# A change to a kernel

A Trainium2 kernel in Tile. Each change is traced through the code before it is run; then its result is given, and at the end why.

## The inputs

From the reference program:

~~~python
D_MODEL = 1024
BATCH = 1
SEQ = 512
DEPTH = 2
GRID_W = 64
CTX_LEN = 256
N_BRANCH = 4
BRANCH_W = D_MODEL // 2
CONV_W = 3
MLSTM_HEADS = 4
MLSTM_HD = BRANCH_W // MLSTM_HEADS
MLSTM_CHUNK = 64
POOL_WINDOWS = (2, 4, 8, 16)
POOL_GW = BRANCH_W // len(POOL_WINDOWS)
ATT_HEAD_DIM = 64
ATT_Q_HEADS = BRANCH_W // ATT_HEAD_DIM
ATT_KV_HEADS = 2
ATT_WINDOW = 128
ATT_BLOCK = 128
ROPE_BASE = 10000.0
SC_W = BRANCH_W
D_FF = 2816
EPS = 1e-6
SPLITS = (BRANCH_W, BRANCH_W, BRANCH_W, BRANCH_W, 4 * MLSTM_HEADS,
          BRANCH_W,
          ATT_Q_HEADS * ATT_HEAD_DIM, ATT_KV_HEADS * ATT_HEAD_DIM, ATT_KV_HEADS * ATT_HEAD_DIM,
          SC_W, SC_W, SC_W,
          N_BRANCH * D_MODEL)
IN_WIDTH = sum(SPLITS)
kernel_name = 'hybrid_mlstm_pool_swa_conv_diffusion_block'
_drawn_inputs = setup_inputs
def setup_inputs(seed: int = 0) -> dict:
    key = jax.random.key(seed)
    ks = jax.random.split(key, 20)
    D = D_MODEL
    nrm = lambda k, shape, s: jax.random.normal(k, shape, jnp.float32) * s
    x = nrm(ks[0], (BATCH, SEQ, D), 1.0)
    c = nrm(ks[1], (BATCH, D), 1.0)
    ctx = nrm(ks[2], (BATCH, CTX_LEN, D), 1.0)
    c_ctx = nrm(ks[3], (D,), 1.0)
    w_mod = nrm(ks[4], (DEPTH, D, 6 * D), 0.5 * D ** -0.5)
    b_mod = nrm(ks[5], (DEPTH, 6 * D), 0.01)
    norm_g = 1.0 + nrm(ks[6], (DEPTH, 4, D), 0.05)
    w_in = nrm(ks[7], (DEPTH, D, IN_WIDTH), D ** -0.5)
    mlstm_qk_conv = nrm(ks[8], (DEPTH, CONV_W, 2 * BRANCH_W), CONV_W ** -0.5)
    in_bias = nrm(ks[9], (DEPTH, 2, MLSTM_HEADS), 0.1)
    f_bias = jnp.linspace(3.0, 6.0, MLSTM_HEADS)[None, None] + nrm(ks[10], (DEPTH, 2, MLSTM_HEADS), 0.1)
    mlstm_gate_bias = jnp.concatenate([in_bias, f_bias], axis=1)
    pool_w = nrm(ks[11], (DEPTH, len(POOL_WINDOWS), POOL_GW, POOL_GW), POOL_GW ** -0.5)
    pool_scale = 1.0 + nrm(ks[12], (DEPTH, BRANCH_W), 0.05)
    attn_sink = nrm(ks[13], (DEPTH, ATT_Q_HEADS), 0.5)
    sconv_w = nrm(ks[14], (DEPTH, CONV_W, SC_W), CONV_W ** -0.5)
    w_branch = nrm(ks[15], (DEPTH, N_BRANCH, BRANCH_W, D), BRANCH_W ** -0.5)
    w_out = nrm(ks[16], (DEPTH, D, D), D ** -0.5)
    ffn_up = nrm(ks[17], (DEPTH, D, 2 * D_FF), D ** -0.5)
    ffn_conv = nrm(ks[18], (DEPTH, CONV_W, 2 * D_FF), CONV_W ** -0.5)
    ffn_down = nrm(ks[19], (DEPTH, D_FF, D), D_FF ** -0.5)
    return {'x': x, 'c': c, 'ctx': ctx, 'c_ctx': c_ctx, 'w_mod': w_mod, 'b_mod': b_mod, 'norm_g': norm_g,
            'w_in': w_in, 'mlstm_qk_conv': mlstm_qk_conv, 'mlstm_gate_bias': mlstm_gate_bias,
            'pool_w': pool_w, 'pool_scale': pool_scale, 'attn_sink': attn_sink, 'sconv_w': sconv_w,
            'w_branch': w_branch, 'w_out': w_out, 'ffn_up': ffn_up, 'ffn_conv': ffn_conv, 'ffn_down': ffn_down}
def setup_inputs(seed=0):
    import zlib
    import numpy as np
    out = dict(_drawn_inputs(seed))
    spreads = {}
    factors = {}
    for name, (base, spread) in spreads.items():
        noise = np.random.default_rng([zlib.crc32(name.encode()), seed]).standard_normal(out[name].shape)
        drawn = base * np.exp(spread * noise) if base else spread * noise
        out[name] = jnp.asarray(drawn.astype(out[name].dtype))
    for name, factor in factors.items():
        out[name] = (out[name] * factor).astype(out[name].dtype)
    return out
~~~

## The kernel

This version passes the check below. Parts that the changes do not touch are left out, as marked.

~~~python
import math
from itertools import cycle
from contextlib import ExitStack
import concourse.bass as bass
import concourse.tile as tile
from concourse import mybir
from concourse.bass import ds, ts
from concourse._compat import with_exitstack
F32 = mybir.dt.float32
F32R = mybir.dt.float32r
AF = mybir.ActivationFunctionType
ALU = mybir.AluOpType
AX = mybir.AxisListType
PSUM = bass.MemoryType.PSUM
P = 128
ARENA = 121 * 256
RATE_GATES = (1, 1.2)
RATE_MOD = 0.25
# ... lines 19 to 29 stand in the diff
TC = 256
T = 768
NT = 6
HM = 4
DFF = 2816
NF = DFF // P
EPS = 1e-6
O_Q, O_K, O_V, O_O, O_G, O_P = 0, 512, 1024, 1536, 2048, 2064
O_AQ, O_AK, O_AV = 2576, 3088, 3216
O_S9, O_S10, O_S11, O_BG = 3344, 3856, 4368, 4880
@with_exitstack
def block_kernel(
    ctx: ExitStack,
    tc: tile.TileContext,
    x,
    c,
    ctx_in,
    c_ctx,
    w_mod,
# ... lines 49 to 59 left out
    ffn_up,
    ffn_conv,
    ffn_down,
# ... lines 63 to 68 left out
):
    nc = tc.nc
    PE, ACT, DVE, POOL = nc.tensor, nc.scalar, nc.vector, nc.gpsimd
    uid = [0]
    def nm(s):
        uid[0] += 1
        return f"{s}_{uid[0]}"
# ... lines 76 to 79 left out
    class Arena:
# ... lines 81 to 84 left out
        def take(self, n, top=False):
            n = (n + 7) // 8 * 8
            if top:
# ... lines 88 to 90 left out
                off = f[0] + f[1]
                self.free = [f for f in self.free if f[1] > 0]
                return off, n
            best = None
            runs, i = [], 0
            while i < len(self.free):
# ... lines 97 to 99 left out
                runs.append((i, k, sum(f[1] for f in self.free[i : k + 1])))
                i = k + 1
            for i0, k0, run in runs:
                for i in range(i0, k0 + 1):
                    size, age = 0, 0
                    for k in range(i, k0 + 1):
                        size += self.free[k][1]
                        age = max(age, self.free[k][2])
                        if size >= n:
                            inside = self.free[i][0] > self.free[i0][0]
                            key = (inside, run > n, run, age)
# ... lines 111 to 116 left out
            off = self.free[i][0]
            end = off + n
            rest = [[max(f[0], end), f[0] + f[1] - max(f[0], end), f[2]] for f in self.free[i : k + 1]]
            self.free[i : k + 1] = [f for f in rest if f[1] > 0]
            return off, n
        def give(self, off, n):
            self.clock += 1
            self.free.append([off, n, self.clock])
            self.free.sort()
    class Pool:
        def __init__(self, top=False):
            self.tags = {}
            self.top = top
        def tile(self, shape, dt, tag, name=None, bufs=1):
            n = math.prod(shape[1:])
            slots = self.tags.setdefault(tag, [])
            if len(slots) < bufs:
                s = arena.take(n, self.top)
            else:
                s = slots.pop(0)
                assert s[1] >= n, tag
            slots.append(s)
            return at(name, shape, dt, arena.base + 4 * s[0])
        def place(self, tag):
            return arena.base + 4 * self.tags[tag][-1][0]
        def release(self, *tags):
            for tg in tags or list(self.tags):
                for s in self.tags.pop(tg):
                    arena.give(*s)
    RAW, WH = 5, 3
    words = 2 * KC * T + (RAW + WH) * 1024 + ARENA
# ... lines 148 to 150 left out
    def at(name, shape, dt, off):
        return nc.alloc_sbuf_tensor_at(nm(name), shape, dt, offset=off).ap()
    UH = at("UH", [P, KC, T], F32R, base)
    UL = at("UL", [P, KC, T], F32R, base + 4 * KC * T)
    ring = base + 8 * KC * T
    arena = Arena(ring + 4096 * (RAW + WH), ARENA)
    slots = {
        "raw": [ring + 4096 * i for i in range(RAW)],
        "wh": [ring + 4096 * (RAW + i) for i in range(WH)],
    }
    def slot(kind):
        s = slots[kind].pop(0)
        slots[kind].append(s)
        return s
    def more_slots(raw):
        for _ in range(raw):
            slots["raw"].append(arena.base + 4 * arena.take(1024)[0])
    class Lent:
        def __init__(self, **counts):
            self.got = []
            for kind, n in counts.items():
                for _ in range(n):
                    piece = arena.take(1024)
                    off = arena.base + 4 * piece[0]
                    slots[kind].append(off)
                    self.got.append((kind, off, piece))
        def back(self):
            for kind, off, piece in self.got:
                slots[kind].remove(off)
                arena.give(*piece)
    ps_ = {"mm": 2, "b2": 1, "b1": 2, "pool": tc.alloc_tile_pool(name="psum", bufs=1, space=PSUM)}
    def pst(tag, w):
        return ps_["pool"].tile([P, w], F32, tag=tag, name=nm(tag), bufs=ps_[tag])
    def mm():
        return pst("mm", 1024)
    def b2():
        return pst("b2", 1024)
    def b1():
        return pst("b1", 512)
    def small(tag, n, bufs):
        return perm.tile([P, n], F32, tag=tag, name=nm(tag), bufs=bufs)
    crow = t(perm, [16, P], "crow")
    nc.sync.dma_start(crow[0:8, :], c.rearrange("o (k q) -> (o k) q", q=P))
    nc.scalar.dma_start(crow[8:16, :], c_ctx.rearrange("(k q) -> k q", q=P))
    ident = t(perm, [P, P], "ident")
    nc.scalar.dma_start(ident, k_ident)
    mhalf = t(perm, [P, 1], "mhalf")
    POOL.memset(mhalf, -0.5)
    sel = t(perm, [P, 2, 2], "sel")
    POOL.memset(sel, 0.0)
    POOL.memset(sel[:, 0, 0:1], 1.0)
    POOL.memset(sel[:, 1, 1:2], 1.0)
    selr = t(perm, [P, 2, 2], "selr", F32R)
    ACT.copy(selr, sel)
    lnc = t(perm, [P, 1], "lnc")
    POOL.memset(lnc, -0.5 * math.log(P) - 2.0 * math.log(2.0))
    one = t(perm, [P, 1], "one")
    POOL.memset(one, 1.0)
# ... lines 209 to 212 left out
    cc = t(perm, [P, 2, KC], "cc")
    DVE.tensor_copy(cc.rearrange("p v k -> p (v k)"), cps[:, 0:16])
    cth = t(perm, [P, 2, KC], "cth")
    ACT.activation(cth, cc, AF.Tanh, scale=0.5)
    DVE.scalar_tensor_tensor(cth, cth, 1.0, cc, op0=ALU.add, op1=ALU.mult)
    sc = t(perm, [P, KC, 2], "sc")
# ... lines 219 to 223 left out
    rows_d = [tc.dram_tile([8, 1544], F32, name=f"rows{i}") for i in range(2)]
    def split(raw):
        raw, off = raw
        h = at("wh", [P, 1024], F32R, slot("wh"))
        lo = at("wl", [P, 1024], F32R, off)
        ACT.copy(h, raw)
        POOL.tensor_sub(lo, raw, h.bitcast(F32))
        return h, lo
    def load(src, k):
        off = slot("raw")
        raw = at("raw", [P, 1024], F32, off)
        nc.sync.dma_start(raw.rearrange("p (k c) -> p k c", k=k), src)
        return raw, off
    ahead = {}
    def wcols(l, w, col):
        if (l, col) in ahead and w.tensor.name == w_in.tensor.name:
            return ahead.pop((l, col))
        return split(load(w[:, col : col + P].rearrange("(k p) c -> p k c", p=P), KC))
    def umap(part, q):
        a, b = (0, TX) if part == 0 else (TX, T)
        return [(UL if q else UH)[:, k, a:b] for k in range(KC)]
    def spans(hx, hc, cut=TX):
        return ([(0, c0, c0 + cut) for c0 in range(0, TX, cut)] if hx else []) + ([(1, TX, T)] if hc else [])
    def proj_steps(ps, wh, wl, uh, ul, n, off, sps, stops=(), parts=1):
        passes = []
        for c in range(parts):
            ks = range(c * n // parts, (c + 1) * n // parts)
            passes += [(wh, (uh, ul)[q], i) for i in ks for q in range(2)] + [(wl, uh, i) for i in ks]
        for pi, (w, u, i) in enumerate(passes):
            lw = w[:, off(i) : off(i) + P]
            s, e = pi == 0, pi == 3 * n - 1
            for part, c0, c1 in sps:
                r = u[part][i][:, c0 - TX * part : c1 - TX * part]
# ... lines 257 to 262 left out
    def fm_steps(wts, ps, sps, stops=(), parts=1):
        u = [{sp[0]: umap(sp[0], q) for sp in sps} for q in range(2)]
        return proj_steps(ps, *wts, u[0], u[1], KC, lambda i: i * P, sps, stops, parts)
    def fm(l, w, col, hc, place=mm):
        wts = wcols(l, w, col)
        ps = place()
# ... lines 269 to 271 left out
    def fms(l, w, cols, cut, on, mid):
        wts = [wcols(l, w, col) for col, _ in cols]
        pss = [b2() if i == 2 else mm() for i in range(len(cols))]
        sps = spans(True, any(hc for _, hc in cols), cut)
        n = 0
        for i, sp in enumerate(sps):
# ... lines 278 to 280 left out
            for wt, ps, (col, hc) in zip(wts, pss, cols):
# ... lines 282 to 287 left out
        return pss
# ... lines 289 to 295 left out
        ps = b1()
# ... lines 297 to 313 left out
    halves = (slice(0, D // 2), slice(D // 2, D))
    mods = [perm.tile([P, 6, KC, 2], F32, tag="mod", name=nm("mod"), bufs=2) for _ in range(2)]
    def mod_finish(l, ch, row, md, ks=slice(0, KC)):
        pc = pcs[l][0]
        ps = b1()
        for k in range(KC)[ks]:
# ... lines 320 to 324 left out
        mc = mods[l][:, ch, ks]
        shape = [P, len(range(KC)[ks]), 2]
        DVE.tensor_tensor(
            mc,
            ps[:, 0:16].rearrange("p (k v) -> p k v", v=2)[:, ks],
            pc[:, ch * 8 : ch * 8 + 8][:, ks].unsqueeze(2).to_broadcast(shape),
            op=ALU.add,
        )
        if ch in (1, 4):
            g = pc[:, 48 + (0 if ch == 1 else 16) :][:, 0:8][:, ks]
            DVE.scalar_tensor_tensor(mc, mc, 1.0, g.unsqueeze(2).to_broadcast(shape), op0=ALU.add, op1=ALU.mult)
        elif ch in (2, 5):
            g = pc[:, 48 + (8 if ch == 2 else 24) :][:, 0:8]
            gc = md.tile([P, 2, KC], F32, tag="gc", name=nm("gc"), bufs=1)
            DVE.tensor_tensor(
                gc.rearrange("p v k -> p k v"), mc, g.unsqueeze(2).to_broadcast([P, KC, 2]), op=ALU.mult
# ... lines 341 to 345 left out
            nc.sync.dma_start(gdram[l, ch // 3].rearrange("v (k q) -> (v k) q", q=P), gr)
    def mod_dve(l, ch, md):
        vs = (0, 1) if (l == 0 or ch < 2) else (0,)
        row = []
        for hf in range(2):
            acc = {v: md.tile([P, 512], F32, tag=f"macc{v}", name=nm("macc"), bufs=1) for v in vs}
            for k2 in range(4):
                mr = md.tile([P, 2, 512], F32, tag="mraw", name=nm("mraw"), bufs=2)
                nc.sync.dma_start(
                    mr,
                    w_mod[l, k2 * 256 : (k2 + 1) * 256, ch * D + hf * 512 : ch * D + (hf + 1) * 512].rearrange(
                        "(k p) c -> p k c", p=P
                    ),
                )
                for kk in range(2):
                    k = 2 * k2 + kk
                    for v in vs:
                        if k == 0:
                            DVE.tensor_scalar(acc[v], mr[:, kk], sc[:, k, v : v + 1], None, op0=ALU.mult)
                        else:
                            DVE.scalar_tensor_tensor(
                                acc[v], mr[:, kk], sc[:, k, v : v + 1], acc[v], op0=ALU.mult, op1=ALU.add
                            )
                if k2 == 1:
                    yield
            ps = b1()
            hi = at("mh", [P, 2, 512], F32R, md.place("mraw"))
            for i, v in enumerate(vs):
                lo = at("ml", [P, 512], F32R, md.place(f"macc{v}"))
                ACT.copy(hi[:, v], acc[v])
                POOL.tensor_sub(lo, acc[v], hi[:, v].bitcast(F32))
                for m in (hi[:, v], lo):
                    PE.matmul(
                        ps[0:2, :],
                        lhsT=selr[:, v, :],
                        rhs=m,
                        start=i == 0 and m is not lo,
                        stop=i == len(vs) - 1 and m is lo,
                    )
            r = md.tile([2, 512], F32, tag="mrow", name=nm("mrow"), bufs=2)
            ACT.copy(r, ps[0:2, :])
            row.append(r)
            yield
        mod_finish(l, ch, row, md)
    def mod_load(tag, ch, hf, k2, md):
        mr = md.tile([P, 2, 512], F32, tag=tag, name=nm(tag), bufs=4)
        nc.sync.dma_start(
            mr,
            w_mod[0, k2 * 256 : (k2 + 1) * 256, ch * D + hf * 512 : ch * D + (hf + 1) * 512].rearrange(
# ... lines 395 to 398 left out
    def mod_row(ch, hf, ps, md):
        r = md.tile([2, 512], F32, tag=f"row{ch}", name=nm("mrow"), bufs=2)
        ACT.copy(r, ps[0:2, :])
        mod_finish(0, ch, {hf: r}, md, slice(4 * hf, 4 * hf + 4))
    def mod_first(ch, hf, md):
        acc = [md.tile([P, 512], F32, tag=f"macc{v}", name=nm("macc"), bufs=1) for v in range(2)]
        for k2 in range(4):
            mr = mod_load("mraw", ch, hf, k2, md)
# ... lines 407 to 416 left out
        ps = b1()
        for v in range(2):
            PE.matmul(ps[0:2, :], lhsT=sel[:, v, :], rhs=acc[v], start=v == 0, stop=v == 1)
        mod_row(ch, hf, ps, md)
        yield
    def mod_pe(ch, hf, md):
        ps = b1()
        for k2 in range(4):
            mr = mod_load("praw", ch, hf, k2, md)
            for kk in range(2):
                k = 2 * k2 + kk
                PE.matmul(ps[0:2, :], lhsT=sc[:, k, :], rhs=mr[:, kk], start=k == 0, stop=k == KC - 1)
            yield
        mod_row(ch, hf, ps, md)
    def square(np_, ss, src):
        sq = np_.tile([P, D // 2], F32, tag="sq", name=nm("sq"), bufs=2)
        ACT.activation(sq, src, AF.Square, scale=D**-0.5, accum_out=ss)
    def rstd(s0, s1):
        ms = small("ms", 1, 6)
        POOL.tensor_scalar(ms, s0, s1, EPS, op0=ALU.add, op1=ALU.add)
        r = small("rs", 1, 6)
        POOL.tensor_tensor(r, ms, mhalf, op=ALU.pow)
        return r
    def to_u(np_, l, which, j0, xns, ks=range(KC), inplace=None):
        part = 0 if j0 < 4 else 1
# ... lines 442 to 444 left out
        for k in ks:
# ... lines 446 to 448 left out
            src, uh, ul = ps[:, 0:n], UH[:, k, o : o + n], UL[:, k, o : o + n]
            if inplace is None:
                tt = np_.tile([P, n], F32, tag="tt", name=nm("tt"), bufs=3)
            else:
                tt = inplace[:, j0 : j0 + len(xns), k * P : (k + 1) * P]
                src, uh, ul = (z.rearrange("p (j t) -> p j t", t=P) for z in (src, uh, ul))
            ACT.activation(tt, src, AF.Identity, scale=a[:, k, part : part + 1], bias=b[:, k, part : part + 1])
# ... lines 456 to 458 left out
    def gains(np_, l, which, hc):
        gs = []
        for part in range(2 if hc else 1):
            g = np_.tile([P, D], F32, tag=f"gt{part}", name=nm("gt"), bufs=1)
            nc.sync.dma_start(g, gdram[l, which, part].partition_broadcast(P))
            gs.append(g)
        return gs
    def residual(np_, gs, j, y, src, v, dst, last):
        xr = np_.tile([P, D], F32, tag="xr", name=nm("xr"), bufs=2)
        nc.sync.dma_start(xr, src)
# ... lines 469 to 483 left out
    def dwconv(dst, src, w, hc):
        n = T if hc else TX
        ACT.activation(dst[:, 0:n], src[:, 0:n], AF.Copy, scale=w[1])
        for a, b in ((0, TX),) + (((TX, T),) if hc else ()):
            DVE.scalar_tensor_tensor(
                dst[:, a + 1 : b], src[:, a : b - 1], w[0], dst[:, a + 1 : b], op0=ALU.mult, op1=ALU.add
            )
            DVE.scalar_tensor_tensor(
                dst[:, a : b - 1], src[:, a + 1 : b], w[2], dst[:, a : b - 1], op0=ALU.mult, op1=ALU.add
            )
    def gate_prep(l, gp, cols):
        graw = t(gp, [P, KC, 16], "graw")
        nc.sync.dma_start(graw, w_in[l][:, O_G : O_G + 16].rearrange("(k p) c -> p k c", p=P))
        gh = t(gp, [P, KC, 100], "gh", F32R)
        gl = t(gp, [P, KC, 100], "gl", F32R)
        POOL.memset(gh.bitcast(F32), 0.0)
        POOL.memset(gl.bitcast(F32), 0.0)
        brow = t(gp, [1, 100], "brow")
        POOL.memset(brow, 0.0)
        ones = t(gp, [1, 256], "ones")
        POOL.memset(ones, 1.0)
        for i, q in enumerate((0, 2, 1, 3)):
            s = graw[:, :, 4 * q : 4 * q + 4]
            ACT.copy(gh[:, :, 32 * i : 32 * i + 4], s)
            DVE.tensor_sub(gl[:, :, 32 * i : 32 * i + 4], s, gh[:, :, 32 * i : 32 * i + 4].bitcast(F32))
            nc.sync.dma_start(brow[:, 32 * i : 32 * i + 4], gate_bias[l, q : q + 1, :])
        ps = mm()
        for c0 in range(0, T, 256):
            PE.matmul(ps[0:100, c0 : c0 + 256], lhsT=brow, rhs=ones, start=True, stop=False)
            for pi, (w, u) in enumerate(((gh, UH), (gh, UL), (gl, UH))):
                for k in range(KC):
                    PE.matmul(
# ... lines 516 to 519 left out
                        stop=pi == 2 and k == KC - 1,
# ... lines 521 to 525 left out
        for dst, p0 in ((ig, 0), (lf, 64)):
            POOL.memset(dst, 0.0)
# ... lines 528 to 534 left out
        DVE.scalar_tensor_tensor(lf, lf, 0.0, t1, op0=ALU.min, op1=ALU.subtract)
        m = row("m")
        DVE.tensor_tensor_scan(m, lf, ig, 0.0, op0=ALU.add, op1=ALU.max)
        keep = row("t1")
        POOL.memset(keep, 1.0)
        POOL.memset(keep[:, 0:T:P], 0.0)
        b = row("b")
        DVE.tensor_tensor_scan(b, keep, lf, 0.0, op0=ALU.mult, op1=ALU.add)
# ... lines 543 to 546 left out
        mp = row("mp", NT)
        POOL.memset(mp[:, 0:1], 0.0)
        DVE.tensor_copy(mp[:, 1:NT], m[:, P - 1 : T - 1 : P])
        stg = row("stg", 1544)
        dcy = row("dcy", 8)
        POOL.memset(dcy, 0.0)
        DVE.tensor_tensor(dcy[:, 0:NT], rr[:, P - 1 : T : P], mp, op=ALU.add)
        ACT.activation(stg[:, 1536:1544], dcy, AF.Exp)
        def natural(dst, src, fn):
            fn(dst[0:4, TX:T], src[0:4, 0:TC], lnc[0:4])
            fn(dst[0:4, 0:TX], src[0:4, TC:T], lnc[0:4])
            fn(dst[32:36, 0:T][:, ::-1], src[32:36, 0:T], lnc[32:36])
        POOL.memset(stg[:, 0:1536], 0.0)
# ... lines 560 to 562 left out
        DVE.tensor_tensor(v3(t2), v3(rr), mp.unsqueeze(2).to_broadcast([R, NT, P]), op=ALU.add)
# ... lines 564 to 567 left out
        for i in range(3):
            n_ = row(f"nat{i}")
            POOL.memset(n_, 0.0)
            nat.append(n_)
        natural(nat[0], cs, lambda o, i, b: DVE.tensor_scalar(o, i, b, None, op0=ALU.add))
        t3 = row("lf")
        DVE.tensor_tensor(
            v3(t3), v3(cs), rr[:, P - 1 : T : P].unsqueeze(2).to_broadcast([R, NT, P]), op=ALU.add
# ... lines 576 to 579 left out
        ps = mm()
# ... lines 581 to 596 left out
    def attention(l, ap, pools, kept, ys, pc, sk, mid):
        hc = l == 0
        rope, mask, kh, kl, vv = kept
        def roped(ps, hcx):
            n = T if hcx else TX
            q = ap.tile([P, T], F32, tag="qraw", name=nm("qraw"), bufs=2)
            ACT.copy(q[:, 0:n], ps[:, 0:n])
# ... lines 604 to 612 left out
        for g in range(2):
            s = slice(64 * g, 64 * g + 64)
            o = slice(64 - 64 * g, 128 - 64 * g)
            ACT.copy(kh[g][s, :], k[s, :])
            ACT.copy(kh[g][o, :], k[s, :])
# ... lines 618 to 620 left out
        ACT.copy(v, psv[:, 0:T])
        for j0, n in ((0, 4), (4, 2)):
# ... lines 623 to 625 left out
            src = pv[:, 0 : n * P].rearrange("p (j g c) -> p j g c", g=2, c=64)
            ACT.copy(vv[:, j0 : j0 + n, :, 0:64], src)
            DVE.tensor_sub(vv[:, j0 : j0 + n, :, 64:128], src, vv[:, j0 : j0 + n, :, 0:64].bitcast(F32))
# ... lines 629 to 631 left out
        for jq in range(4):
            q = roped(psq.pop() if psq else fm(l, w_in[l], O_AQ + jq * P, hc), hc)
            n = T if hc else TX
            X = bp.tile([P, 2, T], F32R, tag="X", name=nm("X"), bufs=2)
            for hd in range(2):
                s = slice(64 * hd, 64 * hd + 64)
                o = slice(64 - 64 * hd, 128 - 64 * hd)
                ACT.copy(X[s, hd, 0:n], q[s, 0:n])
# ... lines 640 to 642 left out
            for i in range(6 if hc else 4):
# ... lines 644 to 684 left out
                def finish(i=i, jq=jq, g=g, kts=kts, pt=pt):
# ... lines 686 to 697 left out
                    for k0 in range(0, len(kts), 2):
# ... lines 699 to 710 left out
                        ACT.copy(ph[:, 0:nn], tp[:, 0:nn])
# ... lines 712 to 717 left out
                    lo = bp.tile([64, 256], F32, tag="avl", name=nm("avl"), bufs=1)
                    ACT.copy(lo, av[64:128, 0:256])
                    yr = bp.tile([P, P], F32, tag="yr", name=nm("yr"), bufs=2)
                    for hd in range(2):
                        DVE.tensor_add(
                            yr[64 * hd : 64 * hd + 64, :], av[0:64, hd * P : (hd + 1) * P], lo[:, hd * P : (hd + 1) * P]
                        )
                    part, o = (0, i * P) if i < 4 else (1, (i - 4) * P)
                    yh, yl = ys[part][0][jq], ys[part][1][jq]
                    ACT.copy(yh[:, o : o + P], yr)
# ... lines 728 to 731 left out
    def mlstm_head(l, h, cols, pc, ml, ct, hml):
# ... lines 733 to 735 left out
        def conv_silu(col, f, tag, c):
            w = T if c else TX
            ps = fm(l, w_in[l], col, c)
            cv = ct.tile([P, T], F32, tag="ct", name=nm("cv"), bufs=2)
            dwconv(cv, ps, [pc[:, 80 + 8 * i + f :][:, 0:1] for i in range(3)], c)
            th = ct.tile([P, T], F32, tag="ct", name=nm("th"), bufs=2)
            ACT.activation(th[:, 0:w], cv[:, 0:w], AF.Tanh, scale=0.5)
            o = ml.tile([P, T], F32, tag=tag, name=nm(tag), bufs=1)
            DVE.scalar_tensor_tensor(o[:, 0:w], th[:, 0:w], 1.0, cv[:, 0:w], op0=ALU.add, op1=ALU.mult)
# ... lines 745 to 748 left out
        ps = fm(l, w_in[l], O_V + h * P, True)
        vs = ct.tile([P, T], F32, tag="ct", name=nm("vs"), bufs=2)
        ACT.copy(vs, ps[:, 0:T])
        v1 = ml.tile([P, NT, 130], F32, tag="v1", name=nm("v1"), bufs=1)
        POOL.memset(v1[:, :, 128:129], 1.0)
# ... lines 754 to 771 left out
        for d in range(2):
# ... lines 773 to 778 left out
            POOL.affine_select(
# ... lines 780 to 787 left out
            E.append(e)
# ... lines 789 to 806 left out
        for d in range(2):
# ... lines 808 to 811 left out
            for a in range(2):
# ... lines 813 to 816 left out
                for i, j in enumerate(js):
# ... lines 818 to 830 left out
                    C.append(cn)
            qs = ml.tile([P, T], F32, tag="qs", name=nm("qs"), bufs=1)
            POOL.tensor_mul(qs[:, 0:n], q2[:, 0:n], ib[:, 0:n])
# ... lines 834 to 842 left out
            for a in range(2):
# ... lines 844 to 853 left out
                rb_ = d2.unsqueeze(2).to_broadcast([P, nj, P])
# ... lines 855 to 863 left out
        ps = fm(l, w_in[l], O_O + h * P, hc)
# ... lines 865 to 871 left out
    def new_ys(yp, hc):
        return [
            [[yp.tile([P, w], F32R, tag=f"y{q}{part}", name=nm("ys"), bufs=4) for _ in range(4)] for q in range(2)]
            if (part == 0 or hc)
            else None
            for part, w in ((0, TX), (1, TC))
        ]
    def put_ys(ys, f, src, hc):
        for part, (a, b) in enumerate(((0, TX), (TX, T))):
            if part == 1 and not hc:
                continue
            h, lo = ys[part][0][f], ys[part][1][f]
            ACT.copy(h, src[:, a:b])
            DVE.tensor_sub(lo, src[:, a:b], h.bitcast(F32))
# ... lines 886 to 902 left out
    def merge(l, nb, ys, acc, ct, first, kept):
# ... lines 904 to 907 left out
        for f in range(8):
# ... lines 909 to 914 left out
            if ff == 0:
                bw = split(
                    load(w_branch[l, nb, :, f * P : (f + 2) * P].rearrange("(k p) c -> p k c", p=P), 4)
# ... lines 918 to 920 left out
            if first:
# ... lines 922 to 926 left out
    def sconv_branch(l, ys, pc, ct):
        hc = l == 0
        n = T if hc else TX
        for f in range(4):
            pss = []
            for o in (O_S10, O_S11, O_S9):
                ps = fm(l, w_in[l], o + f * P, hc)
                if o == O_S10:
                    z = ct.tile([P, T], F32, tag="pd", name=nm("z"))
                    ACT.copy(z[:, 0:n], ps[:, 0:n])
                elif o == O_S11:
                    DVE.tensor_mul(z[:, 0:n], ps[:, 0:n], z[:, 0:n])
                    cv = ct.tile([P, T], F32, tag="sa", name=nm("zc"))
                    dwconv(cv, z, [pc[:, 104 + 4 * i + f :][:, 0:1] for i in range(3)], hc)
                else:
                    DVE.tensor_mul(cv[:, 0:n], ps[:, 0:n], cv[:, 0:n])
                    put_ys(ys, f, cv, hc)
                yield
    def pool_branch(l, ys, pc, ct):
# ... lines 946 to 948 left out
        for g in range(4):
            ps = fm(l, w_in[l], O_P + g * P, hc)
            pd = ct.tile([P, WD], F32, tag="pd", name=nm("pd"))
            POOL.memset(pd[:, 0:16], 0.0)
            POOL.memset(pd[:, 528:544], 0.0)
            ACT.copy(pd[:, 16:528], ps[:, 0:TX])
            if hc:
                POOL.memset(pd[:, 800:816], 0.0)
                ACT.copy(pd[:, 544:800], ps[:, TX:T])
# ... lines 958 to 982 left out
            last = ending
            yield
        last()
        yield
    def run(*gens):
        live = [[g, r, 0.0] for g, r in gens]
        while live:
            for g in list(live):
                g[2] += g[1]
                while g[2] >= 1:
                    g[2] -= 1
                    try:
                        next(g[0])
                    except StopIteration:
                        live.remove(g)
                        break
    def seq(*gens):
        for g in gens:
            yield from g
# ... lines 1002 to 1018 stand in the diff
            "21": (UH[:, 4:8, 0:HT], UL[:, 4:8, 0:HT]),
            "22": (UH[:, 4:8, HT:T], UL[:, 4:8, HT:T]),
        }
        blocks = lambda j, k0: Y[:, j, k0 * P : (k0 + 4) * P].rearrange("p (k t) -> p k t", t=P)
        ths, tls, tfs = [], [], []
        for i in range(4):
            ths.append(t(tp, [P, 4, HT], f"th{i}", F32R))
# ... lines 1026 to 1031 stand in the diff
            DVE.tensor_sub(t1, blocks(j + 3, 0), blocks(j, 0))
            DVE.tensor_sub(t2, blocks(j + 3, 4), t1)
            DVE.tensor_sub(t4, blocks(j, 4), t2)
            DVE.tensor_sub(t3, blocks(j + 3, 4), blocks(j + 3, 0))
        for i in (1, 0, 2, 3):
# ... lines 1037 to 1051 stand in the diff
                PE.matmul(
                    ps,
                    lhsT=w[r][:, o + k * P : o + (k + 1) * P],
                    rhs=B[b][q][:, k],
                    start=start and i == 0,
                    stop=stop and i == 11,
                    skip_group_check=True,
# ... lines 1059 to 1083 stand in the diff
                pend.pop()()
            product(a, w1, 512, "21", True, True)
            DVE.tensor_add(gx[:, 0:HT], a, p1)
            product(b, w12, 512, "T2", False, True)
            ACT.copy(u1, b)
            product(c, w12, 0, "T1", True, True)
            product(b, w34, 0, "T3", False, True)
            ACT.copy(u2, b)
            DVE.tensor_add(vx[:, HT:T], c, u2)
            def rest():
                product(b, w22, 0, "T4", False, True)
                ACT.copy(vx[:, 0:HT], b)
                product(c, w34, 512, "22", False, True)
# ... lines 1097 to 1118 stand in the diff
        def down(ps, f, w, a, i):
            for pi, (q, r) in enumerate(((0, 0), (0, 1), (1, 0))):
                for h in halves:
                    PE.matmul(
                        ps[:, h],
                        lhsT=a[q][:, i * P : (i + 1) * P],
                        rhs=w[r][:, h],
                        start=pi == 0 and f == 0,
                        stop=pi == 2 and f == NF - 1,
                    )
        def finish(j, ps):
            v = yb.tile([P, D], F32, tag="y", name=nm("y"), bufs=4)
            residual(np_, gs, j, ps, x1d[j * P : (j + 1) * P, :], v, x2d[j * P : (j + 1) * P, :], False)
            return v
        state = {}
        def sweeps():
            done = []
            u = iter(())
            for s in range(2):
                pss = [mm(), mm(), b2()]
                last = NF - LAST_DOWN if s else NF
                for f in range(last):
                    w, a = factors(s, f)
                    for i in range(3):
                        down(pss[i], f, w, a, i)
                        if f > 3:
                            next(u, None)
                    yield
                if s == 0:
                    done = [finish(j, pss[j]) for j in range(3)]
                    u = to_u(np_, 1, 0, 0, done[0:2])
                else:
                    list(u)
                    fs = [(f, *factors(s, f)) for f in range(last, NF)]
                    for i in range(3):
                        for f, w, a in fs:
                            down(pss[i], f, w, a, i)
                        if i == 2:
                            list(u)
                        done.append(finish(3 + i, pss[i]))
                        if i == 0:
                            u = to_u(np_, 1, 0, 2, done[2:4])
# ... lines 1161 to 1168 stand in the diff
            yield from late
            np_.release()
            yb.release()
        return ending(state["late"])
    def make_rows():
        def rows(wr, w, k, bufs, eng=POOL):
            raw, _ = load(w[k * P : (k + 1) * P, :].unsqueeze(1), 1)
            h = wr.tile([P, 1024], F32R, tag="wrh", name=nm("wrh"), bufs=bufs)
            lo = wr.tile([P, 1024], F32R, tag="wrl", name=nm("wrl"), bufs=bufs)
            ACT.copy(h, raw)
            eng.tensor_sub(lo, raw, h.bitcast(F32))
            return h, lo
        return rows
    def xsrc(l, j):
        if l == 0:
            return x[0, j * P : (j + 1) * P, :] if j < 4 else ctx_in[0, (j - 4) * P : (j - 3) * P, :]
        return x2d[j * P : (j + 1) * P, :]
    n0 = Pool()
    xts = []
    def load_x(j):
        xt = n0.tile([P, D], F32, tag="x0" if j < 4 else "x1", name=nm("x0"), bufs=4)
        xts.append(xt)
        if j < 4:
            nc.sync.dma_start(xt, xsrc(0, j))
    def first(j):
# ... lines 1194 to 1202 left out
    def firsts():
        for j in range(4):
            yield
            load_x(j)
            first(j)
# ... lines 1208 to 1212 left out
    for hf in range(2):
        run((mod_first(1, hf, n0), 1), (mod_pe(0, hf, n0), 1), (firsts() if hf == 0 else iter(()), 1))
        list(to_u(n0, 0, 0, 0, xts[0:4], range(4 * hf, 4 * hf + 4)))
    n0.release(*[tg for tg in n0.tags if tg not in ("x1", "sq", "tt")])
    def late():
# ... lines 1218 to 1220 left out
        for j in (4, 5):
            first(j)
# ... lines 1223 to 1228 left out
    for l in range(2):
        if l == 1:
            more_slots(raw=2)
# ... lines 1232 to 1235 left out
        yp = Pool(l == 0)
        cols = t(yp, [P, 2, 324], "cols")
        ys = new_ys(yp, hc)
        ap = Pool()
        kept = att_prep(l, ap)
        gp = Pool()
# ... lines 1242 to 1249 left out
        bp = Pool()
        pools.append(bp)
        side = [(gates, RATE_GATES[l])]
        if l == 0:
            side.append((seq(*[mod_dve(0, ch, bp) for ch in (2, 4, 3, 5)]), RATE_MOD))
        run((att, 1), *side)
        bp.release()
        ap.release()
        mg = Pool()
        acc = [t(mg, [P, n], f"acc{f}") for f in range(8)]
        for tg in ("pd", "sa", "sb"):
            t(mg, [P, 816], tg)
        hml = [t(mg, [P, n], f"hml{f}") for f in range(4)]
        ml = Pool()
# ... lines 1264 to 1271 left out
        mp = Pool()
        y4 = []
        def heads():
# ... lines 1275 to 1277 left out
            y4.extend(new_ys(mp, hc))
# ... lines 1279 to 1281 left out
        run((heads(), 1), (fills(), 1))
        yp.release()
        mg.release("ct", "pd", "sa", "sb", "pw", *[f"hml{f}" for f in range(4)])
        wr = Pool()
        rows = make_rows()
        fc = conv_params(l)
        ws = []
        for k, _ in enumerate(merge(l, 0, y4, acc, mg, False, True)):
            if k < 6:
                ws.append(rows(wr, w_out[l], k, KC, DVE))
        mg.release("th")
        mp.release()
        ws += [rows(wr, w_out[l], k, KC) for k in range(len(ws), KC)]
        if not hc:
            UH, UL = (at("U1", [P, KC, TX], F32R, base + 4 * KC * TX * i) for i in range(2))
            arena.give(-(RAW + WH) * 1024 - 2 * KC * TC, 2 * KC * TC)
# ... lines 1298 to 1304 left out
        yb = Pool()
# ... lines 1306 to 1310 left out
        np_ = Pool()
        gs = gains(np_, l, 0, hc)
        late = iter(())
        for j in range(njs):
            ps = mm() if j % 3 < 2 else b2()
            for k in range(KC):
                for pi, (m_, q) in enumerate(((UH, 0), (UH, 1), (UL, 0))):
                    for h in halves:
                        PE.matmul(
                            ps[:, h],
                            lhsT=m_[:, k, j * P : (j + 1) * P],
                            rhs=ws[k][q][:, h],
                            start=pi == 0 and k == 0,
                            stop=pi == 2 and k == KC - 1,
# ... lines 1325 to 1330 left out
        wr.release()
        wr = Pool()
        fp = Pool()
        if hc:
            pcs[1] = params(1, nc.sync)
            late = fast_ffn(fc, Y, late, yb, np_, wr, fp)
            continue
        more_slots(raw=4)
        ring = cycle((mm, mm, b2))
        pss = []
        def up_pair(f):
            cv = []
            cols = [q * DFF + f * P for q in range(2)]
            if f == 0:
                cols = [(col, hc) for col in cols + [P]]
                pss.extend(fms(l, ffn_up[l], cols, 256, 3 if hc else 0, late))
                np_.release()
            for q in range(2):
                ps = pss.pop(0) if pss else fm(l, ffn_up[l], cols[q], hc, lambda: next(ring)())
                cvt = fp.tile([P, T], F32, tag="cv", name=nm("fcv"), bufs=3)
                dwconv(cvt, ps, [fc[:, 44 * i + 22 * q + f :][:, 0:1] for i in range(3)], hc)
                cv.append(cvt)
            ACT.activation(cv[0][:, 0:n], cv[0][:, 0:n], AF.Silu)
            DVE.tensor_mul(cv[1][:, 0:n], cv[0][:, 0:n], cv[1][:, 0:n])
            ah = wr.tile([P, n], F32R, tag="ah", name=nm("ah"), bufs=5)
            al = wr.tile([P, n], F32R, tag="al", name=nm("al"), bufs=5)
            ACT.copy(ah, cv[1][:, 0:n])
            DVE.tensor_sub(al, cv[1][:, 0:n], ah.bitcast(F32))
            return ah, al
        def down(av, ws, j, ps, i0, i1, hs=(halves,)):
            for hh in hs:
                for i in range(i0, i1):
                    for pi, (q, r) in enumerate(((0, 0), (0, 1), (1, 0))):
                        for h in hh:
                            PE.matmul(
                                ps[:, h],
                                lhsT=av[i][q][:, j * P : (j + 1) * P],
                                rhs=ws[i][r][:, h],
                                start=pi == 0 and i == 0,
# ... lines 1370 to 1383 stand in the diff
                if hi == NF:
                    break
                for j in range(njs):
                    ps = next(ring)()
                    down(pairs[lo:hi], ws, j, ps, 0, hi - lo)
                    if g == 0:
                        ACT.copy(y[j], ps)
                    else:
                        DVE.tensor_add(y[j], ps, y[j])
                yield
            ffn.last = (pairs[lo:hi], ws)
        run((ffn(), 1))
        fp.release()
        np_ = Pool()
        av, ws = ffn.last
# ... lines 1399 to 1410 stand in the diff
                down(av, ws, j, pss[j], 0, len(av), [halves[0:1], halves[1:2]] if end else [halves])
            if j % 2 == 0:
                list(late)
            for h in halves if end else [slice(0, D)]:
                DVE.tensor_add(y[j][:, h], pss[j][:, h], y[j][:, h])
            residual(np_, gs, j, y[j], x1d[j * P : (j + 1) * P, :], y[j], out[0, j * P : (j + 1) * P, :], True)
        np_.release()
        yb.release()
        wr.release()
    ps_["pool"].release()
    perm.release()
_INS = [
    "x",
    "c",
    "ctx",
    "c_ctx",
    "w_mod",
    "b_mod",
    "norm_g",
# ... lines 1430 to 1438 left out
    "ffn_up",
    "ffn_conv",
    "ffn_down",
# ... lines 1442 to 1470 left out
def kernel(**inputs):
# ... lines 1472 to 1478 left out
    src = [(f"in_{n}_dram", inputs[n]) for n in _INS] + list(_constants().items())
    for name, a in src:
        a = _np.ascontiguousarray(a)
        arrays[name] = a
        args.append(nc.dram_tensor(name, a.shape, _mybir.dt.from_np(a.dtype), kind="ExternalInput").ap())
    for i, (shape, dtype) in enumerate(_OUTS):
        dt = _mybir.dt.from_np(_np.dtype(dtype))
        args.append(nc.dram_tensor(f"out_{i}_dram", shape, dt, kind="ExternalOutput").ap())
# ... lines 1487 to 1491 left out
~~~

## The check

Each version is built for the chip and then run in the instruction-level simulator with its race detector on. The run must end, and the outputs must be finite and agree with the reference within bounds. A version can fail by a data race, a semaphore race, a deadlock, NaN or inf, wrong values, a read of memory that it has not written, or a refusal by the build. The simulator fills memory that was never written with NaN and refuses most reads of bytes that still belong to an earlier tile. Tile gives a tile its slot at its first write; tiles of one tag take their slots in the order in which the code first writes them, while other ready work may be reordered; a deadlock over slots is found when the kernel is built.

## Change 1, to the kernel above

~~~diff
--- before.py
+++ after.py
@@ -19,11 +19,10 @@
 FIRST_GATES = (9, 18)
 GATE_STOPS = (8, 16)
 KV_CUT = (512, 256)
-EDGES = ((0, 3, 6, 9, 12, 15, 17, 22), (0, 4, 8, 12, 15, 18, 22))
-DOWN_ROWS = (5, 4)
-DOWN_AHEAD = (2, 1)
+EDGES = (0, 4, 8, 12, 15, 18, 22)
+DOWN_ROWS = 4
+DOWN_AHEAD = 1
 LAST_DOWN = 4
-RATE_MOD1 = 0.6
 D = 1024
 KC = 8
 TX = 512
@@ -1002,17 +1001,43 @@
     a_d = tc.dram_tile([NF, P, T], F32, name="a_d")
     HT = T // 2
     def fast_ffn(fc, Y, late, yb, np_, wr, fp):
-        rows = make_rows()
+        mp = Pool()
         def conv_act(f, gps, vps):
-            cg = fp.tile([P, T], F32, tag="cg", name=nm("cg"), bufs=2)
+            cg = fp.tile([P, T], F32, tag="cg", name=nm("cg"), bufs=1)
             dwconv(cg, gps, [fc[:, 44 * i + f :][:, 0:1] for i in range(3)], True)
-            cv = fp.tile([P, T], F32, tag="cv", name=nm("cv"), bufs=3)
+            cv = fp.tile([P, T], F32, tag="cv", name=nm("cv"), bufs=2)
             dwconv(cv, vps, [fc[:, 44 * i + 22 + f :][:, 0:1] for i in range(3)], True)
             ACT.activation(cg, cg, AF.Silu)
             DVE.tensor_mul(cv, cg, cv)
             nc.sync.dma_start(a_d[f], cv)
+        def part(src, off, n=1024):
+            h = at("wh", [P, n], F32R, slot("wh"))
+            lo = at("wl", [P, n], F32R, off)
+            ACT.copy(h, src)
+            POOL.tensor_sub(lo, src, h.bitcast(F32))
+            return h, lo
+        def prepare(f):
+            r1, o1 = load(ffn_up[0][:, f * P : (f + 1) * P].rearrange("(k p) c -> p k c", p=P), KC)
+            r2, o2 = load(ffn_up[0][:, DFF + f * P : DFF + (f + 1) * P].rearrange("(k p) c -> p k c", p=P), KC)
+            os12, os34 = slot("raw"), slot("raw")
+            s12 = at("s12", [P, 1024], F32, os12)
+            s34 = at("s34", [P, 1024], F32, os34)
+            lo, hi = slice(0, 512), slice(512, 1024)
+            DVE.tensor_add(s12[:, lo], r2[:, lo], r2[:, hi])
+            DVE.tensor_sub(s12[:, hi], s12[:, lo], r1[:, lo])
+            DVE.tensor_sub(s34[:, lo], r1[:, lo], r2[:, lo])
+            DVE.tensor_sub(s34[:, hi], r1[:, hi], s12[:, hi])
+            w1 = part(r1, o1)
+            w12 = part(s12, os12)
+            w34 = part(s34, os34)
+            return w1, w12, w34, part(r2[:, hi], o2 + 2048, 512)
+        def outs():
+            return [fp.tile([P, T], F32, tag=tg, name=nm(tg), bufs=2) for tg in ("gx", "vx")]
         pss = fms(0, ffn_up[0], [(0, True), (DFF, True)], 256, 2, late)
         np_.release()
+        first = outs()
+        for o, ps in zip(first, pss):
+            ACT.copy(o, ps[:, 0:T])
         tp = Pool()
         B = {
             "11": (UH[:, 0:4, 0:HT], UL[:, 0:4, 0:HT]),
@@ -1026,6 +1051,7 @@
             tf = t(tp, [P, 4, HT], f"tl{i}")
             tfs.append(tf)
             tls.append(at("tl", [P, 4, HT], F32R, tp.place(f"tl{i}")))
+        ready = prepare(1)
         for j in range(3):
             sl = slice(j * P, (j + 1) * P)
             t1, t2, t3, t4 = (tf[:, :, sl] for tf in tfs)
@@ -1037,15 +1063,9 @@
             ACT.copy(ths[i], tfs[i])
             (DVE, POOL)[i % 2].tensor_sub(tls[i], tfs[i], ths[i].bitcast(F32))
             B[f"T{i + 1}"] = (ths[i], tls[i])
-        conv_act(0, *pss)
+        conv_act(0, *first)
         yb.release()
-        lent = Lent(raw=4, wh=4)
-        def part(src, off, n=1024):
-            h = at("wh", [P, n], F32R, slot("wh"))
-            lo = at("wl", [P, n], F32R, off)
-            ACT.copy(h, src)
-            POOL.tensor_sub(lo, src, h.bitcast(F32))
-            return h, lo
+        lent = Lent(raw=3, wh=4)
         def product(ps, w, o, b, start, stop):
             passes = [(0, q, k) for k in range(4) for q in range(2)] + [(1, 0, k) for k in range(4)]
             for i, (r, q, k) in enumerate(passes):
@@ -1059,25 +1079,12 @@
                 )
         cs = b2()
         pend = []
-        def pair(f):
-            r1, o1 = load(ffn_up[0][:, f * P : (f + 1) * P].rearrange("(k p) c -> p k c", p=P), KC)
-            r2, o2 = load(ffn_up[0][:, DFF + f * P : DFF + (f + 1) * P].rearrange("(k p) c -> p k c", p=P), KC)
-            os12, os34 = slot("raw"), slot("raw")
-            s12 = at("s12", [P, 1024], F32, os12)
-            s34 = at("s34", [P, 1024], F32, os34)
-            lo, hi = slice(0, 512), slice(512, 1024)
-            DVE.tensor_add(s12[:, lo], r2[:, lo], r2[:, hi])
-            DVE.tensor_sub(s12[:, hi], s12[:, lo], r1[:, lo])
-            DVE.tensor_sub(s34[:, lo], r1[:, lo], r2[:, lo])
-            DVE.tensor_sub(s34[:, hi], r1[:, hi], s12[:, hi])
-            w1 = part(r1, o1)
-            w12 = part(s12, os12)
-            w34 = part(s34, os34)
-            w22 = part(r2[:, hi], o2 + 2048, 512)
+        def pair(f, weights):
+            w1, w12, w34, w22 = weights
             X = mm()
             a, b, c = X[:, 0:HT], X[:, 512 : 512 + HT], cs[:, 512 * (f % 2) :][:, 0:HT]
-            p1, u1, u2 = (fp.tile([P, HT], F32, tag=tg, name=nm(tg), bufs=2) for tg in ("p1", "u1", "u2"))
-            gx, vx = (fp.tile([P, T], F32, tag=tg, name=nm(tg), bufs=2) for tg in ("gx", "vx"))
+            p1, u1, u2 = (fp.tile([P, HT], F32, tag=tg, name=nm(tg), bufs=1) for tg in ("p1", "u1", "u2"))
+            gx, vx = outs()
             product(b, w1, 0, "11", True, True)
             ACT.copy(p1, b)
             if pend:
@@ -1097,22 +1104,25 @@
                 DVE.tensor_add(gx[:, HT:T], c, u1)
                 conv_act(f, gx, vx)
             pend.append(rest)
-        for f in range(1, NF):
-            pair(f)
-        pend.pop()()
-        lent.back()
+        def ups():
+            pair(1, ready)
+            yield
+            for f in range(2, NF):
+                pair(f, prepare(f))
+                yield
+            pend.pop()()
+        run((ups(), 1), (seq(*[mod_dve(1, ch, mp) for ch in (1, 0)]), 0.4))
         tp.release()
         fp.release()
-        mp = Pool()
         np_ = Pool()
         yb = Pool()
         gs = gains(np_, 0, 1, True)
         def factors(s, f):
-            w = rows(wr, ffn_down[0], f, DOWN_ROWS[0])
+            w = split(load(ffn_down[0][f * P : (f + 1) * P, :].unsqueeze(1), 1))
             af = wr.tile([P, HT], F32, tag="af", name=nm("af"), bufs=3)
             nc.sync.dma_start(af, a_d[f, :, s * HT : (s + 1) * HT])
-            ah = wr.tile([P, HT], F32R, tag="ah", name=nm("ah"), bufs=DOWN_ROWS[0])
-            al = wr.tile([P, HT], F32R, tag="al", name=nm("al"), bufs=DOWN_ROWS[0])
+            ah = wr.tile([P, HT], F32R, tag="ah", name=nm("ah"), bufs=5)
+            al = wr.tile([P, HT], F32R, tag="al", name=nm("al"), bufs=5)
             ACT.copy(ah, af)
             DVE.tensor_sub(al, af, ah.bitcast(F32))
             return w, (ah, al)
@@ -1161,8 +1171,9 @@
                         elif i == 2:
                             u = to_u(np_, 1, 0, 4, done[4:6])
                     state["late"] = u
-        run((sweeps(), 1), (seq(*[mod_dve(1, ch, mp) for ch in (1, 0, 2, 4, 3, 5)]), RATE_MOD1))
+        run((sweeps(), 1), (seq(*[mod_dve(1, ch, mp) for ch in (2, 4, 3, 5)]), 0.4))
         mp.release()
+        lent.back()
         wr.release()
         np_.release("gt0", "gt1", "xr", "sq")
         def ending(late):
@@ -1370,14 +1381,14 @@
                                 stop=pi == 2 and i == len(av) - 1,
                             )
         def ffn():
-            edges = EDGES[l]
+            edges = EDGES
             pairs = [up_pair(0)]
             for g in range(len(edges) - 1):
                 lo, hi = edges[g], edges[g + 1]
                 while len(pairs) < hi:
                     pairs.append(up_pair(len(pairs)))
                     yield
-                ws = [rows(wr, ffn_down[l], f, DOWN_ROWS[l]) for f in range(lo, hi)]
+                ws = [rows(wr, ffn_down[l], f, DOWN_ROWS) for f in range(lo, hi)]
                 if hi < NF:
                     pairs.append(up_pair(hi))
                     yield
@@ -1399,12 +1410,12 @@
         gs = gains(np_, l, 1, hc)
         late = iter(())
         pss = []
-        for j in range(DOWN_AHEAD[l]):
+        for j in range(DOWN_AHEAD):
             pss.append(next(ring)())
             down(av, ws, j, pss[j], 0, len(av) - 1)
         for j in range(njs):
             end = j == njs - 1
-            if j < DOWN_AHEAD[l]:
+            if j < DOWN_AHEAD:
                 down(av, ws, j, pss[j], len(av) - 1, len(av))
             else:
                 pss.append(next(ring)())
~~~

### Trace

1. Hunks, in order.
- Constants: `EDGES` becomes one tuple, `DOWN_ROWS = 4`, `DOWN_AHEAD = 1`, and `RATE_MOD1` goes.
- `fast_ffn` head: `rows` is dropped and `mp = Pool()` moves up. `cg` goes to 1 buffer and `cv` to 2. `part` moves up, `prepare(f)` is split off from `pair`, and `outs()` makes `gx`/`vx`.
- After `fms`: both PSUM results are copied to `first` by ACT.
- `ready = prepare(1)` is placed before the T-matrix loop and before `Lent`.
- `conv_act(0, *first)` replaces the PSUM form. `Lent(raw=4, wh=4)` becomes `Lent(raw=3, wh=4)`, after `yb.release()`.
- `pair(f, weights)`: `p1`, `u1`, `u2` go to 1 buffer.
- `ups()` runs beside `mod_dve` for chunks 1 and 0. `factors` uses `split(load(...))`, `ah`/`al` use 5 buffers, and `lent.back()` moves after the sweeps.
- Layer 1: `EDGES`, `DOWN_ROWS` and `DOWN_AHEAD` lose their index.

2. Constants. The layer 1 values were `(0, 4, 8, 12, 15, 18, 22)`, 4 and 1, and the new scalars equal them. Every printed use of the three names is changed with them. `RATE_MOD1` has one printed use, which is replaced by 0.4. Layer 1 is unaltered here.

3. `first`. `gx` and `vx` are [128, 768] F32 and `ps[:, 0:T]` is 768 wide inside a 1024-wide PSUM tile. ACT may read PSUM and write SBUF. `conv_act(0, *first)` reads them afterwards. With two buffers, `pair(1)` takes the second slots and `pair(2)` the first ones again, after `conv_act(0)` in code order. The copies also free the PSUM tiles, so `mm()` in `pair(1)` waits on nothing unusual.

4. Are there enough ring slots when `ready = prepare(1)` runs? `RAW, WH = 5, 3`, and `slots["wh"]` is built with `range(WH)`, so three entries. `slot` does `pop(0)` then `append`, so any four successive takes from three entries give the same address for the first and the fourth. Call the list A, B, C:
- `w1 = part(r1, o1)`: h at A, 1024 words.
- `w12 = part(s12, os12)`: h at B.
- `w34 = part(s34, os34)`: h at C.
- `part(r2[:, hi], o2 + 2048, 512)`: h at A again, 512 words.

The rotation left by `fms` only changes which physical slot is called A.

5. Does something enlarge "wh" before that point? The printed `more_slots` appends only to "raw", and its printed calls are under layer 1. The only printed `Lent` call is `lent = Lent(raw=3, wh=4)`, later than `prepare(1)`. Some lines between are left out, so an unseen earlier loan cannot be excluded, but none is printed. In the version before, every `pair` ran after `Lent(raw=4, wh=4)` with 7 wh slots, so four takes were distinct.

6. Who reads A next? `pair(1, ready)` unpacks `w1` and calls `product(b, w1, 0, "11", True, True)`. Its stationary operand is `w[r][:, o + k * P : o + (k + 1) * P]`, with r = 0, o = 0 and k = 0..3: words 0 to 511 of A. Those are exactly the 512 words that the high part of `w22` wrote. The low part of `w1` sits at `o1`, still intact. The product therefore uses high(W22) + low(W11) instead of high(W11) + low(W11). The `w1` read at offset 512 ("21") is intact.

7. Could dependency tracking repair this? The order of the code is write `w1.h`, write `w22.h`, read `w1.h`. Honouring it through semaphores keeps exactly that order, so the read gets the later bytes. There is no unordered access here, because overlapping addresses are what the passing ring relies on too. The `at` handles name fixed addresses, not pool tiles, and the bytes have been written, so neither NaN fill nor a pool ownership check is evidently met. The values are finite numbers of weight size.

8. The next trip. After `prepare(1)` the wh list is B, C, A, and `Lent` appends L1..L4. `pair(1)` leaves `rest` pending, and `prepare(2)` is evaluated before `pair(2)` pops it. `prepare(2)` takes B, C, A, L1: its `w1` overwrites `w12(1).h`, its `w12` overwrites `w34(1).h` and its `w34` overwrites `w22(1).h`. The pending `rest` then does `product(b, w22, 0, "T4", ...)` and `product(c, w34, 512, "22", ...)` with weights of f = 2. So both halves of `vx` for f = 1 are also damaged.

9. Raw list likewise. `prepare(1)` takes R1 (r1), R2 (r2), R3 (s12), R4 (s34), leaving R5, R1, R2, R3, R4, then three lent. `prepare(2)` takes R5, R1, R2, R3. Its `s12` on R2 covers `w22(1).lo` at `o2 + 2048` before `rest` reads it. This is a second, smaller loss.

10. Middle and last trips, f = 10 and 21. There are now 7 wh and 8 raw slots. Two consecutive prepares take 8 wh slots, so the eighth falls on `w1(f-1).h`. Its printed reads precede the pending `rest`; the tail of `rest` is only partly printed. Raw: 8 takes from 8 slots are distinct. The steady state holds as far as shown.

11. Space. During `ups` the words are `fp` 3072 + 1152 + 768 + 1536 = 6528, `tp` 12288 and lent 7168. `mp` adds 2048 + 1024 + 1024. That is near 30100 of 30976 words, within 5 KiB. In bytes: 26112 + 49152 + 28672 + 16384 = 120320 of 123904. Other live pieces may not all be printed, so the total cannot be closed; some risk of a refusal remains. In the sweeps, lent stays held but `tp` and `fp` are gone.

12. `factors` with `split`: 7 wh and 8 raw slots, at most four held for `LAST_DOWN = 4`. `ah`/`al` have 5 buffers. `mod_dve(1, 1)` and `(1, 0)` now run earlier than `to_u(np_, 1, ...)`, so `mods[1]` is ready. These places are sound.

13. Weighing. The slot collision inside `prepare(1)` happens on every schedule and spoils the f = 1 gate and value columns for all tokens with a whole wrong weight block; step 8 adds more. One of 22 feed-forward chunks is then wrong by its own size, far beyond rounding. The result should be finite and wrong. Less likely outcomes are a space refusal, or an unseen loan that makes it right.

Verdict before the run: it gives wrong values (chance of passing: 10 in 100).

### Result

The version read memory that it had not written, or went out of bounds.

~~~text
RuntimeError: Attempt to read data for sbuf tensor wh_2333_9526 (id: 1293) accessed memory that's potentially conflicting with
  - wh_2339_9538 (line 151, id: 1299)
~~~

## Trying a fix

Steps 4 and 6 found it. `wh_2333` is the high part of `w1`, and `wh_2339`, three `part` calls later, that of `w22`; contrary to step 7, the read is refused. `prepare(1)` must follow `Lent`, whose seven wh and eight raw slots also mend steps 8 and 9.

~~~diff
--- before.py
+++ after.py
@@ -1052,5 +1052,4 @@
             tfs.append(tf)
             tls.append(at("tl", [P, 4, HT], F32R, tp.place(f"tl{i}")))
-        ready = prepare(1)
         for j in range(3):
             sl = slice(j * P, (j + 1) * P)
@@ -1067,4 +1066,5 @@
         yb.release()
         lent = Lent(raw=3, wh=4)
+        ready = prepare(1)
         def product(ps, w, o, b, start, stop):
             passes = [(0, q, k) for k in range(4) for q in range(2)] + [(1, 0, k) for k in range(4)]
~~~

With seven wh slots, `prepare(1)` takes A, B, C, L1 and `prepare(2)` takes L2, L3, L4, A; only the finished `w1` is overwritten. Eight raw slots keep two trips apart, so the pending `rest` finds `w34` and `w22` whole. `prepare` takes nothing from the arena, so the order and sizes of its takes are unchanged. What remains is a later fault that this refusal hid, perhaps in the sweeps, where the loan is now held longer; that seems unlikely. Chance of passing: 88 in 100.

The patched version passed the check.

The run confirms that preparing after `Lent` clears the refusal and that no later fault stops the patched version; steps 8 and 9 were never tested alone, and the patched version was not run on a chip. The patch cures the fault: each weight keeps its bytes until its last printed read. It gives up preparing the f = 1 weights before the T matrices and `conv_act(0, *first)`. The refused pair is that of steps 4 and 6; step 8 concerns later reads.

## Why change 1 failed

The deciding rule comes from the check: most reads through one tensor may not meet bytes that another now holds, even when the reads and writes are ordered. Before the change, preparation sat inside `pair`, after the loan, so the ring was longer than one call's takes. By code order a chip would multiply by the wrong high weights too, so it would be harmed (not run).

The trace in hindsight. Steps 4 to 6 found the right slot and pair. Step 7 went wrong: "neither NaN fill nor a pool ownership check is evidently met". It assumed that the refusal concerns only pool tiles and that written bytes are safe to read, but `at` makes a new named tensor over the same address at each call, and the check covers those too. The refusal comes before any output can be compared. Step 13 carried the error into the verdict: it named wrong values and did not list this refusal even among the less likely outcomes.

Step 7's "overlapping addresses are what the passing ring relies on too" blurred the difference: with seven slots the earlier kernel's four takes in one `pair` were distinct.

Step 8 is wrong in "both halves of `vx`": of the two products in `rest`, only that of `w22` goes to `vx`, to its first half, while that of `w34` goes to `gx` by `DVE.tensor_add(gx[:, HT:T], c, u1)`. Step 10 is wrong that the tail of `rest` is only partly printed: the kernel and the diff together print all of it.

The further losses that steps 8 and 9 predicted were not reached by the failing run. In the patched version `prepare(2)` takes L2, L3, L4 and A, and on the raw side R5 and the three lent slots, so neither arises. Step 11's 120320 bytes recount correctly; the patched version keeps the same loan and builds.

To carry over. When weight preparation moves ahead of the loan that enlarges its slot ring, count the takes against the slots present at that moment and over the next prepare too. Most reads through the older address-placed tensor after a newer one has taken its bytes are refused by this checker before wrong values can appear.
